# A change to a kernel

A Trainium2 kernel in Tile for eight cores. Each change is traced through the code before it is run; then its result is given, and at the end why.

## The inputs

From the reference program:

~~~python
D_MODEL = 1024
BATCH = 1
SEQ = 256
DEPTH = 1
DEC_BATCH = 1
DEC_SEQ = 1024
PAST_LEN = 128
N_GROUPS = 4
D_POOL = D_MODEL
D_CONV = D_MODEL
D_FNET = D_MODEL
G_POOL = D_POOL // N_GROUPS
G_FNET = D_FNET // N_GROUPS
POOL_WINDOWS = (2, 4, 8, 16)
CONV_WIDTH = 31
CONV_PAD = CONV_WIDTH // 2
D_FF = 4 * D_MODEL
D_PLE = 256
N_BRANCH = 3
D_IN = D_POOL + 2 * D_CONV + D_FNET + N_BRANCH * D_MODEL
SPLITS = (D_POOL, D_POOL + 2 * D_CONV, D_POOL + 2 * D_CONV + D_FNET)
EPS = 1e-6
kernel_name = "hybrid_pool_conv_fourier_encoder"
_first_inputs = setup_float32
_narrow_inputs = setup_float32
~~~

The reference program's inputs, by name, type and shape, before any split over the cores:

~~~text
x_prompt: bfloat16 [1, 256, 1024]
x_sample: bfloat16 [1, 1024, 1024]
p_prompt: bfloat16 [1, 1, 256, 256]
p_sample: bfloat16 [1, 1, 1024, 256]
norm_mix_g: bfloat16 [1, 1024]
w_in: bfloat16 [1, 1024, 7168]
b_gate: bfloat16 [1, 3072]
pool_w: bfloat16 [1, 4, 256, 256]
pool_scale: bfloat16 [1, 1024]
conv_w: bfloat16 [1, 31, 1024]
conv_b: bfloat16 [1, 1024]
conv_ln_g: bfloat16 [1, 1024]
conv_ln_b: bfloat16 [1, 1024]
conv_out_w: bfloat16 [1, 1024, 1024]
fnet_w: bfloat16 [1, 4, 256, 256]
w_o: bfloat16 [1, 1024, 1024]
norm_ff_g: bfloat16 [1, 1024]
w_ff1: bfloat16 [1, 1024, 4096]
w_ff2: bfloat16 [1, 4096, 1024]
norm_ple_g: bfloat16 [1, 1024]
w_ple_gate: bfloat16 [1, 1024, 1024]
w_ple_proj: bfloat16 [1, 256, 1024]
final_norm_g: bfloat16 [1024]
~~~

## The kernel

This version passes the check below.

~~~python
import numpy as np
import ml_dtypes
from concourse import mybir
import concourse.bass as bass
BF = mybir.dt.bfloat16
F32 = mybir.dt.float32
ACTF = mybir.ActivationFunctionType
ALU = mybir.AluOpType
A8 = ("core_a", "core_b", "hbm")
GROUPS = [list(range(8))]
EPS = 1e-6
NS, NP = 1024, 256
SPLITS = [(0, 112), (112, 160)]
def input_shard_spec():
    return {
        "p_prompt": (None, None, A8, None),
        "p_sample": (None, None, A8, None),
        "conv_w": (None, None, A8),
        "conv_b": (None, A8),
        "fnet_w": (None, ("core_a", "core_b"), None, None),
    }
def _tables():
    bf = ml_dtypes.bfloat16
    ident = np.zeros((128, 160), np.float32)
    ident[np.arange(128), np.arange(128)] = 1.0
    ident[np.arange(128), 128 + np.arange(128) % 32] = 1.0
    c = np.arange(256)
    ang = 2 * np.pi * ((c[:, None] * c[None, :]) % 256) / 256
    chan = np.stack([np.cos(ang), np.sin(ang)], axis=1) / 16.0
    def seq(n):
        half = n // 2
        t = np.arange(half)
        per = []
        for h in range(2):
            k = 2 * np.arange(half) + h
            a = 2 * np.pi * ((t[:, None] * k[None, :]) % n) / n
            per.append(np.stack([np.cos(a), -np.sin(a)], axis=1) / np.sqrt(n))
        return np.stack(per)
    core = np.zeros((8, 40), np.float32)
    for p in range(8):
        g, h = p // 2, p % 2
        w = 2 << g
        core[p, 0] = 1.0 / w
        core[p, 1] = 1.0 if h == 0 else -1.0
        t = np.arange(16)
        lo = np.maximum(t - w // 2, 0)
        core[p, 8:16] = (w / (t + w // 2 - 1 - lo + 1))[:8]
        e = np.arange(8)
        hi = np.minimum(e + w // 2 - 1, 7)
        core[p, 16:24] = w / (hi - (e - w // 2) + 1)
    return (ident.astype(bf), chan.astype(bf), seq(NS).astype(bf), seq(NP).astype(bf), core)
I32 = mybir.dt.int32
ET = mybir.EngineType
def kernel(tc, ins, outs):
    nc = tc.nc
    V, S, T, G = nc.vector, nc.scalar, nc.tensor, nc.gpsimd
    pid = nc.partition_id()
    grp, par = pid >> 1, pid & 1
    wh = nc.s_assert_within(1 << grp, 1, 8)
    t_id, t_chan, t_seq_s, t_seq_p, t_core = _tables()
    c_id = nc.inline_tensor(t_id, name="c_ident")
    c_chan = nc.inline_tensor(t_chan, name="c_chan")
    c_ss = nc.inline_tensor(t_seq_s, name="c_seqs")
    c_sp = nc.inline_tensor(t_seq_p, name="c_seqp")
    c_core = nc.inline_tensor(t_core, name="c_core")
    w_in = ins["w_in"][0]
    w_in_k = w_in.rearrange("(k p) n -> p k n", p=128)
    xs_d, xp_d = ins["x_sample"][0], ins["x_prompt"][0]
    SY = mybir.DependencyInfo(mybir.DependencyClass.Sync, mybir.DependencyReason.DATA)
    issued = []
    DEPTH = 3
    with (
        tc.manual_schedule(engines={ET.PE, ET.Activation, ET.DVE, ET.SP, ET.Pool}),
        tc.sbuf_pool(name="const", bufs=1) as cst,
        tc.sbuf_pool(name="wstream", bufs=8) as wst,
        tc.psum_pool(name="ps", bufs=6) as psp,
        tc.psum_pool(name="pst", bufs=2) as pst,
        tc.sbuf_pool(name="persist", bufs=1) as per,
    ):
        def load(out, src, throttle=True):
            i = nc.sync.dma_start(out=out, in_=src)
            if throttle:
                if len(issued) >= DEPTH:
                    tc.add_manual_dep(i.ins, issued[-DEPTH].ins.name, SY, reason="bounded prefetch")
                issued.append(i)
            return i
        idm = cst.tile([128, 160], BF, name="idm")
        ident = idm[:, 0:128]
        rowsA = cst.tile([40, 128], BF, name="rowsA")
        rowsB = cst.tile([64, 128], BF, name="rowsB")
        corec = cst.tile([128, 40], F32, name="corec")
        warm = cst.tile([128, 2], F32, name="warm")
        epsm = cst.tile([128, 4], F32, name="epsm")
        onesm = cst.tile([128, 128], BF, name="onesm")
        r8 = lambda name: ins[name][0].rearrange("(k p) -> k p", p=128)
        G.dma_start(out=idm[:], in_=c_id[:])
        S.dma_start(out=rowsA[0:8, :], in_=r8("norm_mix_g"))
        G.dma_start(out=rowsA[8:39, :], in_=ins["conv_w"][0])
        G.dma_start(out=rowsA[39:40, :], in_=ins["conv_b"][:])
        G.dma_start(out=corec[:], in_=c_core[bass.ds(pid, 1), :].broadcast_to([128, 40]))
        V.memset(warm[:], 0.0)
        S.activation(warm[:, 1:2], warm[:, 0:1], ACTF.Sigmoid)
        G.memset(epsm[:], -0.5)
        G.memset(onesm[:], 1.0 / 1024)
        chunks = {}
        def wload(key, src, pool=None, name="wchunk"):
            t = (pool or wst).tile([128, 8, 512], BF, name=name)
            for h in range(2):
                load(t[:, 4 * h:4 * h + 4, :], src[:, 4 * h:4 * h + 4, :])
            chunks[key] = t
        hT = per.tile([128, 8, 160], F32, name="hT")
        xg = per.tile([128, 8, 160], BF, name="xg")
        gates = per.tile([128, 24, 160], BF, name="gates")
        ppj = per.tile([128, 8, 160], BF, name="ppj")
        vA = per.tile([128, 40], F32, name="vA")
        vB = per.tile([128, 64], F32, name="vB")
        pT = per.tile([128, 2, 160], BF, name="pT")
        ppw = per.tile([128, 2, 1024], BF, name="ppw")
        plw = per.tile([128, 4, 2, 256], BF, name="plw")
        poolR = per.tile([128, 8, 160], BF, name="poolR")
        convR = per.tile([128, 8, 160], BF, name="convR")
        fR = per.tile([128, 8, 2, 80], BF, name="fR")
        vg = lambda k: vA[:, k:k + 1]
        vb = lambda i: vB[:, i:i + 1]
        kview = lambda name: ins[name][0].rearrange("(k p) n -> p k n", p=128)
        def gate_tiles(ms):
            for m3 in range(0, len(ms), 3):
                grp3 = ms[m3:m3 + 3]
                ps = psp.tile([128, 3, 160], F32, name="mm")
                for q, m in enumerate(grp3):
                    w = chunks[("g", m // 4)]
                    for k in range(8):
                        T.matmul(ps[:, q, :], lhsT=w[:, k, (m % 4) * 128:(m % 4) * 128 + 128], rhs=xg[:, k, :], start=(k == 0), stop=(k == 7))
                    S.activation(gates[:, m, :], ps[:, q, :], ACTF.Sigmoid, bias=vb(m))
        with tc.sbuf_pool(name="stage1", bufs=1) as s1:
            wfn = s1.tile([128, 8, 256], BF, name="wfn")
            wmix = s1.tile([128, 8, 3, 128], BF, name="wmix")
            xT = s1.tile([128, 8, 1280], BF, name="xT")
            xf = s1.tile([128, 8, 640], BF, name="xf")
            xq = [wst.tile([128, 4, 1024], BF, name="wchunk") for _ in range(3)]
            xt = [xq[i // 4][:, i % 4, :] for i in range(12)]
            fw = s1.tile([128, 2, 256], BF, name="fw")
            chm = s1.tile([128, 2, 2, 256], BF, name="chm")
            tsp = s1.tile([128, 2, 128], BF, name="tsp")
            tss = s1.tile([128, 4, 2, 512], BF, name="tss")
            po_s = s1.tile([128, 256], BF, name="po_s")
            po_p = s1.tile([32, 256], BF, name="po_p")
            poolS = s1.tile([128, 8, 160], BF, name="poolS")
            convS = s1.tile([128, 8, 160], BF, name="convS")
            fS = s1.tile([128, 8, 2, 80], BF, name="fS")
            def xload(i):
                src = xs_d[i * 128:(i + 1) * 128, :] if i < 8 else xp_d[(i - 8) * 128:(i - 7) * 128, :]
                load(xt[i], src, False)
            def mload(a):
                load(wmix[:, :, a, :], w_in_k[:, :, bass.ds((1024, 2048, 0)[a] + pid * 128, 128)], False)
            for i in range(4):
                xload(i)
            mload(1)
            mload(0)
            for i in range(4, 10):
                xload(i)
            mload(2)
            load(wfn[:], w_in_k[:, :, bass.ds(3072 + grp * 256, 256)])
            xo_s, xo_p = xt[10], xq[2][0:32, 3, :]
            load(xo_s, xs_d[bass.ds(pid * 128, 128), :])
            load(xo_p, xp_d[bass.ds(pid * 32, 32), :])
            for (r0, name, n) in ((0, "b_gate", 24), (24, "pool_scale", 8), (32, "conv_ln_g", 8), (40, "conv_ln_b", 8), (48, "norm_ff_g", 8), (56, "norm_ple_g", 8)):
                load(rowsB[r0:r0 + n, :], r8(name), False)
            load(fw[:], ins["fnet_w"][0, 0].rearrange("(k p) n -> p k n", p=128))
            load(chm[:], c_chan[:].rearrange("(k p) s n -> p k s n", p=128))
            load(po_s[:], ins["p_sample"][0, 0])
            load(po_p[:], ins["p_prompt"][0, 0])
            load(tss[:], c_ss[bass.ds(par, 1)][0].rearrange("(k p) s n -> p k s n", p=128))
            load(tsp[:], c_sp[bass.ds(par, 1)][0])
            for m in (4, 5, 0, 1, 2, 3):
                wload(("g", m), w_in_k[:, :, 4096 + m * 512:4096 + (m + 1) * 512])
            load(plw[:], ins["pool_w"][0].rearrange("g (k p) n -> p g k n", p=128))
            load(ppw[:], ins["w_ple_proj"][0].rearrange("(k p) n -> p k n", p=128))
            for m in range(2):
                wload(("co", m), kview("conv_out_w")[:, :, m * 512:(m + 1) * 512])
            for m in range(2):
                wload(("wo", m), kview("w_o")[:, :, m * 512:(m + 1) * 512])
            ss = s1.tile([128, 10], F32, name="ss")
            rs = s1.tile([128, 10], F32, name="rs")
            junk = s1.tile([128, 1024], BF, name="junk")
            sig = s1.tile([128, 1280], BF, name="sig")
            vpad = s1.tile([128, 1360], BF, name="vpad")
            upad = s1.tile([128, 1313], BF, name="upad")
            csum = s1.tile([128, 1313], F32, name="csum")
            mch = s1.tile([128, 2, 512], BF, name="mch")
            uf = s1.tile([128, 2, 640], BF, name="uf")
            vf = s1.tile([128, 5, 512], BF, name="vf")
            wp = s1.tile([128, 4, 8], BF, name="wp")
            dw = s1.tile([128, 32, 32], BF, name="dw")
            dd = s1.tile([128, 1280], F32, name="dd")
            RW = 1328
            rep = [s1.tile([128, RW], BF, name="rep%d" % r) for r in range(4)]
            def sq(i):
                S.activation(junk[:], xt[i], ACTF.Square, accum_out=ss[:, i:i + 1])
            def rsq(i, n):
                G.tensor_scalar(out=ss[:, i:i + n], in0=ss[:, i:i + n], scalar1=1.0 / 1024, scalar2=EPS, op0=ALU.mult, op1=ALU.add)
                G.tensor_tensor(out=rs[:, i:i + n], in0=ss[:, i:i + n], in1=epsm[:, 0:n], op=ALU.pow)
            def xmul(i):
                V.tensor_scalar(out=xt[i], in0=xt[i], scalar1=rs[:, i:i + 1], scalar2=None, op0=ALU.mult)
            tps = {}
            def xtr(i):
                tp = pst.tile([128, 8, 128], BF, name="tp")
                for k in range(8):
                    T.transpose(tp[:, k, :], xt[i][:, k * 128:(k + 1) * 128], ident)
                tps[i] = tp
            def xev(i):
                V.tensor_copy(xT[:, :, i * 128:(i + 1) * 128], tps.pop(i)[:])
            def mscale(a):
                for k in range(8):
                    G.tensor_scalar(out=wmix[:, k, a, :], in0=wmix[:, k, a, :], scalar1=vg(k), scalar2=None, op0=ALU.mult)
            def flip(i1, c0):
                S.activation(xf[:, :, c0:c0 + 128], xT[:, :, i1 * 128:(i1 + 1) * 128], ACTF.Copy, scale=corec[:, 1:2])
            def fold(i0, c0):
                G.tensor_tensor(out=xf[:, :, c0:c0 + 128], in0=xf[:, :, c0:c0 + 128], in1=xT[:, :, i0 * 128:(i0 + 1) * 128], op=ALU.add)
            def stage1(a, c0, n):
                ps = psp.tile([128, 512], F32, name="mm")
                for k in range(8):
                    T.matmul(ps[:, :n], lhsT=wmix[:, k, a, :], rhs=xT[:, k, c0:c0 + n], start=(k == 0), stop=(k == 7))
                return ps
            def fproj(c0, n):
                for cb in range(2):
                    ps = psp.tile([128, 512], F32, name="mm")
                    for k in range(8):
                        T.matmul(ps[:, :n], lhsT=wfn[:, k, cb * 128:(cb + 1) * 128], rhs=xf[:, k, c0:c0 + n], start=(k == 0), stop=(k == 7))
                    S.copy(uf[:, cb, c0:c0 + n], ps[:, :n])
            def repc(eng, r, j):
                d, s_ = rep[r][32 * j:32 * j + 32, :], vpad[32 * r:32 * r + 32, 8 * j:8 * j + RW]
                (S.copy if eng is S else eng.tensor_copy)(d, s_)
            vp = pst.tile([128, 128], BF, name="tp")
            T.transpose(vp[:, 0:40], rowsA[:], ident[:40, :40])
            V.tensor_copy(vA[:], vp[:, 0:40])
            V.memset(wp[:], 0.0)
            for r in range(4):
                for j in range(4):
                    nt = min(8, 31 - 8 * j)
                    V.tensor_copy(wp[32 * j:32 * j + 32, r, 0:nt], vA[32 * r:32 * r + 32, 8 + 8 * j:8 + 8 * j + nt])
            for (t, a, b) in ((vpad, 0, 15), (vpad, 1039, 1054), (vpad, 1310, 1360), (upad, 0, 9), (upad, 1033, 1049), (upad, 1305, 1313)):
                G.memset(t[:, a:b], 0.0)
            for i in range(10):
                sq(i)
            rsq(0, 2)
            mscale(1)
            rsq(2, 2)
            mscale(0)
            xmul(0)
            xtr(0)
            xmul(1)
            xtr(1)
            V.tensor_tensor(out=dw[:], in0=wp[:].rearrange("p r i -> p (r i)").unsqueeze(2).broadcast_to([128, 32, 32]),
                            in1=idm[:, 128:160].unsqueeze(1).broadcast_to([128, 32, 32]), op=ALU.mult)
            xev(0)
            xmul(2)
            xtr(2)
            xev(1)
            xmul(3)
            xtr(3)
            xev(2)
            rsq(4, 2)
            rsq(6, 2)
            xmul(4)
            xev(3)
            pg0 = stage1(1, 0, 512)
            xmul(5)
            xtr(4)
            xev(4)
            xtr(5)
            pa0 = stage1(0, 0, 512)
            xmul(6)
            xev(5)
            xtr(6)
            xmul(7)
            xev(6)
            xtr(7)
            xev(7)
            S.activation(sig[:, 0:512], pg0[:], ACTF.Sigmoid)
            V.tensor_tensor(out=vpad[:, 15:527], in0=pa0[:], in1=sig[:, 0:512], op=ALU.mult)
            rsq(8, 2)
            xmul(8)
            xmul(9)
            pg1 = stage1(1, 512, 512)
            xtr(8)
            xtr(9)
            xev(8)
            xev(9)
            pa1 = stage1(0, 512, 512)
            S.activation(sig[:, 512:1024], pg1[:], ACTF.Sigmoid)
            for i in range(4):
                flip(i + 4, 128 * i)
                fold(i, 128 * i)
                if i == 0:
                    mscale(2)
            for k in range(8):
                G.tensor_scalar(out=wfn[:, k, :], in0=wfn[:, k, :], scalar1=vg(k), scalar2=None, op0=ALU.mult)
            flip(9, 512)
            fold(8, 512)
            pg2 = stage1(1, 1024, 256)
            S.activation(sig[:, 1024:1280], pg2[:, :256], ACTF.Sigmoid)
            pa2 = stage1(0, 1024, 256)
            V.tensor_tensor(out=vpad[:, 527:1039], in0=pa1[:], in1=sig[:, 512:1024], op=ALU.mult)
            V.tensor_tensor(out=vpad[:, 1054:1310], in0=pa2[:, :256], in1=sig[:, 1024:1280], op=ALU.mult)
            for (d0, n, c0) in ((0, 128, pid * 128), (128, 32, pid * 32 + 1024)):
                G.tensor_tensor(out=xg[:, :, d0:d0 + n], in0=xT[:, :, bass.ds(c0, n)], in1=vA[:, 0:8].unsqueeze(2).broadcast_to([128, 8, n]), op=ALU.mult)
            pu0 = stage1(2, 0, 512)
            S.copy(upad[:, 9:521], pu0[:])
            repc(S, 3, 3)
            pu1 = stage1(2, 512, 512)
            S.copy(upad[:, 521:1033], pu1[:])
            pu2 = stage1(2, 1024, 256)
            S.copy(upad[:, 1049:1305], pu2[:, :256])
            repc(S, 2, 3)
            for r in range(4):
                for j in range(4):
                    if (r, j) not in ((3, 3), (2, 3)):
                        repc(V, r, j)
            for cb in range(2):
                pm = psp.tile([128, 512], F32, name="mm")
                for s in range(2):
                    for kb in range(2):
                        T.matmul(pm[:, s * 256:(s + 1) * 256], lhsT=chm[:, kb, s, cb * 128:(cb + 1) * 128], rhs=fw[:, kb, :],
                                 start=(kb == 0), stop=(kb == 1))
                S.copy(mch[:, cb, :], pm[:])
            fproj(0, 512)
            fproj(512, 128)
            V.tensor_tensor_scan(out=csum[:], data0=upad[:], data1=upad[:], initial=0.0, op0=ALU.add, op1=ALU.bypass)
            for (c0, n, base) in ((0, 1024, 9), (1024, 256, 1049)):
                V.tensor_tensor(out=dd[:, c0:c0 + n], in0=csum[:, bass.ds(wh + (base - 1), n)],
                                in1=csum[:, bass.ds((base - 1) - wh, n)], op=ALU.subtract)
                V.tensor_tensor(out=dd[:, c0:c0 + 8], in0=dd[:, c0:c0 + 8], in1=corec[:, 8:16], op=ALU.mult)
                V.tensor_tensor(out=dd[:, c0 + n - 8:c0 + n], in0=dd[:, c0 + n - 8:c0 + n], in1=corec[:, 16:24], op=ALU.mult)
                td = n // 8
                o0 = 0 if c0 == 0 else 128
                V.scalar_tensor_tensor(out=poolS[:, :, o0:o0 + td], in0=dd[:, c0:c0 + n].rearrange("p (j t) -> p j t", t=td),
                                       scalar=corec[:, 0:1], in1=upad[:, base:base + n].rearrange("p (j t) -> p j t", t=td),
                                       op0=ALU.mult, op1=ALU.subtract)
            with tc.collective(replica_groups=GROUPS, shared_outs=[poolR[:], convR[:], fR[:]], sems=3) as cc:
                def send(i, dst, src):
                    return cc.remote_dma_broadcast_einops(dst, src, remote_sem=cc.sems[i], rearrange="R p S f -> S p R f")
                i0 = send(0, poolR[:], poolS[:])
                for (b0, n) in ((0, 512), (512, 512), (1039, 256)):
                    ps = psp.tile([128, 512], F32, name="mm")
                    for i in range(8):
                        for r in range(4):
                            T.matmul(ps[32 * r:32 * r + 32, :n], lhsT=dw[:, r * 8 + i, :], rhs=rep[r][:, b0 + i:b0 + i + n],
                                     start=(i == 0), stop=(i == 7), tile_position=(0, 32 * r))
                    if n == 512:
                        j0 = b0 // 128
                        S.activation(convS[:, j0:j0 + 4, 0:128], ps[:].rearrange("p (j t) -> p j t", t=128), ACTF.Identity, bias=vA[:, 39:40])
                    else:
                        S.activation(convS[:, :, 128:160], ps[:, :256].rearrange("p (j t) -> p j t", t=32), ACTF.Identity, bias=vA[:, 39:40])
                i1 = send(1, convR[:], convS[:])
                for tb in range(5):
                    ps = psp.tile([128, 512], F32, name="mm")
                    for cb in range(2):
                        T.matmul(ps[:], lhsT=uf[:, cb, tb * 128:(tb + 1) * 128], rhs=mch[:, cb, :], start=(cb == 0), stop=(cb == 1))
                    if tb % 2 == 0:
                        V.tensor_copy(vf[:, tb, :], ps[:])
                    else:
                        S.copy(vf[:, tb, :], ps[:])
                tp = pst.tile([128, 8, 128], BF, name="tp")
                for k in range(8):
                    T.transpose(tp[:, k, :], xo_s[:, k * 128:(k + 1) * 128], ident)
                S.copy(hT[:, :, 0:128], tp[:])
                tp = pst.tile([128, 8, 128], BF, name="tp")
                for k in range(8):
                    T.transpose(tp[:, k, :32], xo_p[:, k * 128:(k + 1) * 128], ident[:32, :32])
                S.copy(hT[:, :, 128:160], tp[:, :, :32])
                for cb in range(2):
                    ps = psp.tile([128, 512], F32, name="mm")
                    for tb in range(4):
                        for s in range(2):
                            T.matmul(ps[:], lhsT=vf[:, tb, s * 256 + cb * 128:s * 256 + cb * 128 + 128], rhs=tss[:, tb, s, :],
                                     start=(tb == 0 and s == 0), stop=(tb == 3 and s == 1))
                    V.tensor_copy(fS[:, :, cb, 0:64], ps[:].rearrange("p (j t) -> p j t", t=64))
                    pq = psp.tile([128, 512], F32, name="mm")
                    for s in range(2):
                        T.matmul(pq[:, :128], lhsT=vf[:, 4, s * 256 + cb * 128:s * 256 + cb * 128 + 128], rhs=tsp[:, s, :],
                                 start=(s == 0), stop=(s == 1))
                    S.copy(fS[:, :, cb, 64:80], pq[:, :128].rearrange("p (j t) -> p j t", t=16))
                fl = "p r c t -> p r (c t)"
                i2 = send(2, fR[:].rearrange(fl), fS[:].rearrange(fl))
                cc.wait_inc(cc.sems[1], i1, acquire=[convR[:]])
                cc.wait_inc(cc.sems[0], i0, acquire=[poolR[:]])
                cc.wait_inc(cc.sems[2], i2, acquire=[fR[:]])
            vp = pst.tile([128, 128], BF, name="tp")
            T.transpose(vp[:, 0:64], rowsB[:], ident[:64, :64])
            S.copy(vB[:], vp[:, 0:64])
            tp = pst.tile([128, 8, 128], BF, name="tp")
            for k in range(2):
                T.transpose(tp[:, k, :], po_s[:, k * 128:(k + 1) * 128], ident)
                T.transpose(tp[:, 2 + k, :32], po_p[:, k * 128:(k + 1) * 128], ident[:32, :32])
            S.copy(pT[:, :, 0:128], tp[:, 0:2, :])
            S.copy(pT[:, :, 128:160], tp[:, 2:4, :32])
            gate_tiles(list(range(16, 24)))
        GM = ((0, 3), (3, 3), (6, 2))
        def rsqrt(pool, x, src, n, tag):
            V.tensor_scalar(out=x, in0=src, scalar1=EPS, scalar2=None, op0=ALU.add)
            y = pool.tile([128, n], F32, name="rq_y" + tag)
            u = pool.tile([128, n], F32, name="rq_u" + tag)
            V.tensor_scalar(out=y[:].bitcast(I32), in0=x.bitcast(I32), scalar1=1, scalar2=None, op0=ALU.logical_shift_right)
            V.tensor_scalar(out=y[:].bitcast(I32), in0=y[:].bitcast(I32), scalar1=-1.0, scalar2=float(0x5F3759DF), op0=ALU.mult, op1=ALU.add)
            for it in range(3):
                V.scalar_tensor_tensor(out=u[:], in0=y[:], scalar=-0.5, in1=y[:], op0=ALU.mult, op1=ALU.mult)
                V.tensor_tensor(out=u[:], in0=u[:], in1=x, op=ALU.mult)
                V.scalar_tensor_tensor(out=x if it == 2 else y[:], in0=u[:], scalar=1.5, in1=y[:], op0=ALU.add, op1=ALU.mult)
        def bc(ap, n, m):
            return ap.unsqueeze(1).broadcast_to([128, m, n])
        with tc.sbuf_pool(name="stage2", bufs=1, reuse_waits="tile") as sb:
          hg = sb.tile([128, 8, 160], BF, name="hg")
          hid = sb.tile([128, 32, 160], BF, name="hid")
          gfin = sb.tile([128, 1024], BF, name="gfin")
          with tc.sbuf_pool(name="stage2a", bufs=1, reuse_waits="tile") as s2:
            for m in range(8):
                wload(("f1", m), kview("w_ff1")[:, :, m * 512:(m + 1) * 512])
            w2v = ins["w_ff2"][0].rearrange("(g k p) n -> g p k n", p=128, k=8)
            for half in range(2):
                for kg in range(4):
                    wload(("f2", half, kg), w2v[kg][:, :, half * 512:(half + 1) * 512])
                if half == 0:
                    for m in range(2):
                        wload(("pg", m), kview("w_ple_gate")[:, :, m * 512:(m + 1) * 512], sb, "pg%d" % m)
                    load(gfin[:], ins["final_norm_g"][:].unsqueeze(0).broadcast_to([128, 1024]))
            xc = s2.tile([128, 8, 160], BF, name="xc")
            mean = s2.tile([128, 160], F32, name="mean")
            sq1 = s2.tile([128, 8, 160], BF, name="sq1")
            sl = s2.tile([128, 8, 160], BF, name="sl")
            rstd = s2.tile([128, 160], F32, name="rstd")
            t0 = s2.tile([128, 8, 160], BF, name="t0")
            t1 = s2.tile([128, 8, 160], BF, name="t1")
            t2 = s2.tile([128, 8, 160], BF, name="t2")
            mrg = s2.tile([128, 8, 160], BF, name="mrg")
            sq2 = s2.tile([128, 8, 160], BF, name="sq2")
            pm = psp.tile([128, 160], F32, name="mm")
            for k in range(8):
                T.matmul(pm[:], lhsT=onesm[:], rhs=convR[:, k, :], start=(k == 0), stop=(k == 7))
            V.tensor_copy(mean[:], pm[:])
            V.tensor_tensor(out=xc[:], in0=convR[:], in1=bc(mean[:], 160, 8), op=ALU.subtract)
            V.tensor_tensor(out=sq1[:], in0=xc[:], in1=xc[:], op=ALU.mult)
            gate_tiles(list(range(0, 6)))
            pv = psp.tile([128, 160], F32, name="mm")
            for k in range(8):
                T.matmul(pv[:], lhsT=onesm[:], rhs=sq1[:, k, :], start=(k == 0), stop=(k == 7))
            rsqrt(s2, rstd[:], pv[:], 160, "a")
            V.tensor_tensor(out=xc[:], in0=xc[:], in1=bc(rstd[:], 160, 8), op=ALU.mult)
            for cb in range(2):
                for h in range(2):
                    fr = fR[:].rearrange("p (g h) c t -> p h c g t", h=2)[:, h, cb]
                    gg = gates[:, 16:24, :].rearrange("p (g c) t -> p c g t", c=2)[:, cb]
                    oo = t1[:].rearrange("p (g c) t -> p c g t", c=2)[:, cb]
                    for (a, b, u, v) in ((0, 128, 0, 64), (128, 160, 64, 80)):
                        G.tensor_tensor(out=oo[:, :, a:b].rearrange("p g (t h) -> p h g t", h=2)[:, h],
                                        in0=gg[:, :, a:b].rearrange("p g (t h) -> p h g t", h=2)[:, h], in1=fr[:, :, u:v], op=ALU.mult)
            gate_tiles(list(range(6, 12)))
            for k in range(8):
                S.activation(sl[:, k, :], xc[:, k, :], ACTF.Sigmoid, bias=vb(40 + k), scale=vb(32 + k))
                V.tensor_scalar(out=xc[:, k, :], in0=xc[:, k, :], scalar1=vb(32 + k), scalar2=vb(40 + k), op0=ALU.mult, op1=ALU.add)
            gate_tiles(list(range(12, 16)))
            for h in range(2):
                V.tensor_tensor(out=sl[:, 4 * h:4 * h + 4, :], in0=sl[:, 4 * h:4 * h + 4, :], in1=xc[:, 4 * h:4 * h + 4, :], op=ALU.mult)
            for (m0, nm) in GM:
                ps = psp.tile([128, 3, 160], F32, name="mm")
                for q in range(nm):
                    m = m0 + q
                    for cb in range(2):
                        T.matmul(ps[:, q, :], lhsT=plw[:, m // 2, cb, (m % 2) * 128:(m % 2) * 128 + 128], rhs=poolR[:, (m // 2) * 2 + cb, :],
                                 start=(cb == 0), stop=(cb == 1))
                    V.scalar_tensor_tensor(out=t0[:, m, :], in0=ps[:, q, :], scalar=vb(24 + m), in1=gates[:, m, :], op0=ALU.mult, op1=ALU.mult)
            V.tensor_tensor(out=t0[:], in0=t0[:], in1=t1[:], op=ALU.add)
            def dense(groups, key, rhs, evac):
                m0, nm = groups[0]
                pss = [psp.tile([128, 3, 160], F32, name="mm") for _ in range(nm)]
                def mm(ps, q, m, k):
                    w = chunks[(key, m // 4)]
                    T.matmul(ps[:, q, :], lhsT=w[:, k, (m % 4) * 128:(m % 4) * 128 + 128], rhs=rhs[:, k, :], start=(k == 0), stop=(k == 7))
                for k in range(8):
                    for q in range(nm):
                        mm(pss[q], 0, m0 + q, k)
                for q in range(nm):
                    evac(m0 + q, 1, pss[q])
                for (m0, nm) in groups[1:]:
                    ps = psp.tile([128, 3, 160], F32, name="mm")
                    for q in range(nm):
                        for k in range(8):
                            mm(ps, q, m0 + q, k)
                    evac(m0, nm, ps)
            def ev_co(m0, nm, ps):
                V.tensor_tensor(out=t2[:, m0:m0 + nm, :], in0=ps[:, 0:nm, :], in1=gates[:, 8 + m0:8 + m0 + nm, :], op=ALU.mult)
                V.tensor_tensor(out=mrg[:, m0:m0 + nm, :], in0=t2[:, m0:m0 + nm, :], in1=t0[:, m0:m0 + nm, :], op=ALU.add)
            dense(GM, "co", sl, ev_co)
            for (m0, nm) in GM:
                ps = psp.tile([128, 3, 160], F32, name="mm")
                for q in range(nm):
                    for k in range(2):
                        T.matmul(ps[:, q, :], lhsT=ppw[:, k, (m0 + q) * 128:(m0 + q + 1) * 128], rhs=pT[:, k, :], start=(k == 0), stop=(k == 1))
                S.copy(ppj[:, m0:m0 + nm, :], ps[:, 0:nm, :])
            def ev_wo(m0, nm, ps):
                V.tensor_tensor(out=hT[:, m0:m0 + nm, :], in0=ps[:, 0:nm, :], in1=hT[:, m0:m0 + nm, :], op=ALU.add)
                for m in range(m0, m0 + nm):
                    V.tensor_scalar(out=hg[:, m, :], in0=hT[:, m, :], scalar1=vb(48 + m), scalar2=None, op0=ALU.mult)
                S.activation(sq2[:, m0:m0 + nm, :], hT[:, m0:m0 + nm, :], ACTF.Square)
            dense(GM, "wo", mrg, ev_wo)
            pr = pst.tile([128, 160], F32, name="tp")
            r2 = sb.tile([128, 160], F32, name="r2")
            def ev_f1(m0, nm, ps):
                rl = sb.tile([128, 3, 160], BF, name="rl%d" % (m0 % 2))
                S.activation(rl[:, 0:nm, :], ps[:, 0:nm, :], ACTF.Relu)
                V.tensor_tensor(out=hid[:, m0:m0 + nm, :], in0=rl[:, 0:nm, :], in1=rl[:, 0:nm, :], op=ALU.mult)
                if m0 == 0:
                    for m in range(8):
                        T.matmul(pr[:], lhsT=onesm[:], rhs=sq2[:, m, :], start=(m == 0), stop=(m == 7))
                    V.tensor_scalar(out=r2[:], in0=pr[:], scalar1=EPS, scalar2=None, op0=ALU.add)
                    V.reciprocal(r2[:], r2[:])
            dense([(m0, min(3, 32 - m0)) for m0 in range(0, 32, 3)], "f1", hg, ev_f1)
          with tc.sbuf_pool(name="stage2b", bufs=1, reuse_waits="tile") as s3:
            st_ = {}
            for si, (c0, c1) in enumerate(SPLITS):
                n = c1 - c0
                d = dict(n=n, c0=c0, c1=c1)
                for nm_, dt_ in (("hg3", BF), ("sq3", BF), ("tmp", F32), ("h3", BF), ("sq4", BF), ("pg", F32)):
                    d[nm_] = s3.tile([128, 8, n], dt_, name="%s_%d" % (nm_, si))
                d["r3"] = s3.tile([128, n], F32, name="r3_%d" % si)
                d["rf"] = s3.tile([128, 1], F32, name="rf_%d" % si)
                d["ob"] = s3.tile([n, 1024], BF, name="ob_%d" % si)
                d["oa"] = s3.tile([n, 8, 1024], BF, name="oa_%d" % si)
                st_[si] = d
            def ff2(si, half):
                d = st_[si]
                n, c0, c1 = d["n"], d["c0"], d["c1"]
                ps = psp.tile([128, 4, n], F32, name="mm")
                for q in range(4):
                    for k in range(32):
                        w = chunks[("f2", half, k // 8)]
                        T.matmul(ps[:, q, :], lhsT=w[:, k % 8, q * 128:(q + 1) * 128], rhs=hid[:, k, c0:c1], start=(k == 0), stop=(k == 31))
                ms = slice(half * 4, half * 4 + 4)
                V.tensor_tensor(out=d["tmp"][:, ms, :], in0=ps[:], in1=bc(r2[:, c0:c1], n, 4), op=ALU.mult)
                V.tensor_tensor(out=hT[:, ms, c0:c1], in0=d["tmp"][:, ms, :], in1=hT[:, ms, c0:c1], op=ALU.add)
                S.activation(d["sq3"][:, ms, :], hT[:, ms, c0:c1], ACTF.Square)
                for m in range(half * 4, half * 4 + 4):
                    V.tensor_scalar(out=d["hg3"][:, m, :], in0=hT[:, m, c0:c1], scalar1=vb(56 + m), scalar2=None, op0=ALU.mult)
            def norm3(si):
                d = st_[si]
                pr = psp.tile([128, d["n"]], F32, name="mm")
                for m in range(8):
                    T.matmul(pr[:], lhsT=onesm[:], rhs=d["sq3"][:, m, :], start=(m == 0), stop=(m == 7))
                rsqrt(s3, d["r3"][:], pr[:], d["n"], "b%d" % si)
            def ple(si, half):
                d = st_[si]
                n, c0, c1 = d["n"], d["c0"], d["c1"]
                ms = slice(half * 4, half * 4 + 4)
                ps = psp.tile([128, 4, n], F32, name="mm")
                w = chunks[("pg", half)]
                for q in range(4):
                    for k in range(8):
                        T.matmul(ps[:, q, :], lhsT=w[:, k, q * 128:(q + 1) * 128], rhs=d["hg3"][:, k, :], start=(k == 0), stop=(k == 7))
                pg = d["pg"]
                V.tensor_tensor(out=pg[:, ms, :], in0=ps[:], in1=bc(d["r3"][:], n, 4), op=ALU.mult)
                S.activation(pg[:, ms, :], pg[:, ms, :], ACTF.Sigmoid)
            def ple2(si, half):
                d = st_[si]
                n, c0, c1 = d["n"], d["c0"], d["c1"]
                ms = slice(half * 4, half * 4 + 4)
                pg = d["pg"]
                V.tensor_tensor(out=pg[:, ms, :], in0=pg[:, ms, :], in1=ppj[:, ms, c0:c1], op=ALU.mult)
                V.tensor_tensor(out=d["h3"][:, ms, :], in0=pg[:, ms, :], in1=hT[:, ms, c0:c1], op=ALU.add)
                S.activation(d["sq4"][:, ms, :], d["h3"][:, ms, :], ACTF.Square)
            def fin(si):
                d = st_[si]
                n, c0, c1 = d["n"], d["c0"], d["c1"]
                st = psp.tile([128, 1], F32, name="mm")
                otp = pst.tile([128, 8, 128], BF, name="tp")
                for m in range(8):
                    T.transpose(otp[:n, m, :], d["h3"][:, m, :], ident)
                for m in range(8):
                    T.matmul(st[:n, :], lhsT=d["sq4"][:, m, :], rhs=onesm[:, 0:1], start=(m == 0), stop=(m == 7))
                rf, ob, oa = d["rf"], d["ob"], d["oa"]
                V.tensor_scalar(out=rf[:n, :], in0=st[:n, :], scalar1=EPS, scalar2=None, op0=ALU.add)
                G.tensor_tensor(out=rf[:n, :], in0=rf[:n, :], in1=epsm[:n, 0:1], op=ALU.pow)
                V.scalar_tensor_tensor(out=ob[:], in0=otp[:n].rearrange("p k f -> p (k f)"), scalar=rf[:n, :], in1=gfin[:n, :], op0=ALU.mult, op1=ALU.mult)
                with tc.collective(replica_groups=GROUPS, shared_outs=[oa[:]], sems=1) as cc:
                    inc = cc.remote_dma_broadcast_einops(oa[:], ob[:], remote_sem=cc.sems[0], repeat="R p f -> S p R f")
                    cc.wait_inc(cc.sems[0], inc, acquire=[oa[:]])
                osv = outs[1][0].rearrange("(r q) d -> q r d", q=128)
                opv = outs[0][0].rearrange("(r q) d -> q r d", q=32)
                se = min(c1, 128)
                if c0 < se:
                    nc.sync.dma_start(out=osv[c0:se], in_=oa[0:se - c0])
                if c1 > 128:
                    b = max(c0, 128)
                    nc.scalar.dma_start(out=opv[b - 128:c1 - 128], in_=oa[b - c0:n])
            ff2(0, 0)
            ff2(0, 1)
            ff2(1, 0)
            norm3(0)
            ple(0, 0)
            ple(0, 1)
            ple2(0, 0)
            ple2(0, 1)
            ff2(1, 1)
            fin(0)
            norm3(1)
            ple(1, 0)
            ple2(1, 0)
            ple(1, 1)
            ple2(1, 1)
            fin(1)
~~~

## The check

Each version is built for the chip and then run in the instruction-level simulator with its race detector on. The run must end, and the outputs must be finite and agree with the reference within bounds. A version can fail by a data race, a semaphore race, a deadlock, NaN or inf, wrong values, a read of memory that it has not written, or a refusal by the build. The simulator fills memory that was never written with NaN and refuses most reads of bytes that still belong to an earlier tile. Tile gives a tile its slot at its first write; tiles of one tag take their slots in the order in which the code first writes them, while other ready work may be reordered; a deadlock over slots is found when the kernel is built.

## Change 1, to the kernel above

~~~diff
--- before.py
+++ after.py
@@ -68,7 +68,7 @@
     xs_d, xp_d = ins["x_sample"][0], ins["x_prompt"][0]
     SY = mybir.DependencyInfo(mybir.DependencyClass.Sync, mybir.DependencyReason.DATA)
     issued = []
-    DEPTH = 3
+    DEPTH = 4
     with (
         tc.manual_schedule(engines={ET.PE, ET.Activation, ET.DVE, ET.SP, ET.Pool}),
         tc.sbuf_pool(name="const", bufs=1) as cst,
@@ -77,7 +77,7 @@
         tc.psum_pool(name="pst", bufs=2) as pst,
         tc.sbuf_pool(name="persist", bufs=1) as per,
     ):
-        def load(out, src, throttle=True):
+        def load(out, src, throttle=False):
             i = nc.sync.dma_start(out=out, in_=src)
             if throttle:
                 if len(issued) >= DEPTH:
@@ -106,7 +106,7 @@
         def wload(key, src, pool=None, name="wchunk"):
             t = (pool or wst).tile([128, 8, 512], BF, name=name)
             for h in range(2):
-                load(t[:, 4 * h:4 * h + 4, :], src[:, 4 * h:4 * h + 4, :])
+                load(t[:, 4 * h:4 * h + 4, :], src[:, 4 * h:4 * h + 4, :], True)
             chunks[key] = t
         hT = per.tile([128, 8, 160], F32, name="hT")
         xg = per.tile([128, 8, 160], BF, name="xg")
@@ -131,6 +131,7 @@
                     w = chunks[("g", m // 4)]
                     for k in range(8):
                         T.matmul(ps[:, q, :], lhsT=w[:, k, (m % 4) * 128:(m % 4) * 128 + 128], rhs=xg[:, k, :], start=(k == 0), stop=(k == 7))
+                for q, m in enumerate(grp3):
                     S.activation(gates[:, m, :], ps[:, q, :], ACTF.Sigmoid, bias=vb(m))
         with tc.sbuf_pool(name="stage1", bufs=1) as s1:
             wfn = s1.tile([128, 8, 256], BF, name="wfn")
@@ -209,10 +210,10 @@
                     T.transpose(tp[:, k, :], xt[i][:, k * 128:(k + 1) * 128], ident)
                 tps[i] = tp
             def xev(i):
-                V.tensor_copy(xT[:, :, i * 128:(i + 1) * 128], tps.pop(i)[:])
+                (S.copy if i in (6, 8, 9) else V.tensor_copy)(xT[:, :, i * 128:(i + 1) * 128], tps.pop(i)[:])
             def mscale(a):
                 for k in range(8):
-                    G.tensor_scalar(out=wmix[:, k, a, :], in0=wmix[:, k, a, :], scalar1=vg(k), scalar2=None, op0=ALU.mult)
+                    V.tensor_scalar(out=wmix[:, k, a, :], in0=wmix[:, k, a, :], scalar1=vg(k), scalar2=None, op0=ALU.mult)
             def flip(i1, c0):
                 S.activation(xf[:, :, c0:c0 + 128], xT[:, :, i1 * 128:(i1 + 1) * 128], ACTF.Copy, scale=corec[:, 1:2])
             def fold(i0, c0):
@@ -241,43 +242,48 @@
                     V.tensor_copy(wp[32 * j:32 * j + 32, r, 0:nt], vA[32 * r:32 * r + 32, 8 + 8 * j:8 + 8 * j + nt])
             for (t, a, b) in ((vpad, 0, 15), (vpad, 1039, 1054), (vpad, 1310, 1360), (upad, 0, 9), (upad, 1033, 1049), (upad, 1305, 1313)):
                 G.memset(t[:, a:b], 0.0)
-            for i in range(10):
+            for i in range(7):
                 sq(i)
-            rsq(0, 2)
-            mscale(1)
-            rsq(2, 2)
-            mscale(0)
+            rsq(0, 1)
+            rsq(1, 1)
+            rsq(2, 1)
+            rsq(3, 1)
             xmul(0)
             xtr(0)
             xmul(1)
             xtr(1)
-            V.tensor_tensor(out=dw[:], in0=wp[:].rearrange("p r i -> p (r i)").unsqueeze(2).broadcast_to([128, 32, 32]),
-                            in1=idm[:, 128:160].unsqueeze(1).broadcast_to([128, 32, 32]), op=ALU.mult)
             xev(0)
             xmul(2)
             xtr(2)
             xev(1)
+            mscale(1)
             xmul(3)
             xtr(3)
             xev(2)
-            rsq(4, 2)
-            rsq(6, 2)
+            xev(3)
+            mscale(0)
+            rsq(4, 1)
+            rsq(5, 1)
+            rsq(6, 1)
+            pg0 = stage1(1, 0, 512)
             xmul(4)
-            xev(3)
-            pg0 = stage1(1, 0, 512)
+            xtr(4)
             xmul(5)
-            xtr(4)
+            xtr(5)
             xev(4)
-            xtr(5)
+            xev(5)
             pa0 = stage1(0, 0, 512)
             xmul(6)
-            xev(5)
             xtr(6)
+            sq(7)
+            rsq(7, 1)
+            S.activation(sig[:, 0:512], pg0[:], ACTF.Sigmoid)
+            xev(6)
+            sq(8)
+            sq(9)
             xmul(7)
-            xev(6)
             xtr(7)
             xev(7)
-            S.activation(sig[:, 0:512], pg0[:], ACTF.Sigmoid)
             V.tensor_tensor(out=vpad[:, 15:527], in0=pa0[:], in1=sig[:, 0:512], op=ALU.mult)
             rsq(8, 2)
             xmul(8)
@@ -288,18 +294,17 @@
             xev(8)
             xev(9)
             pa1 = stage1(0, 512, 512)
+            mscale(2)
             S.activation(sig[:, 512:1024], pg1[:], ACTF.Sigmoid)
             for i in range(4):
                 flip(i + 4, 128 * i)
                 fold(i, 128 * i)
-                if i == 0:
-                    mscale(2)
             for k in range(8):
-                G.tensor_scalar(out=wfn[:, k, :], in0=wfn[:, k, :], scalar1=vg(k), scalar2=None, op0=ALU.mult)
+                V.tensor_scalar(out=wfn[:, k, :], in0=wfn[:, k, :], scalar1=vg(k), scalar2=None, op0=ALU.mult)
+            pg2 = stage1(1, 1024, 256)
+            S.activation(sig[:, 1024:1280], pg2[:, :256], ACTF.Sigmoid)
             flip(9, 512)
             fold(8, 512)
-            pg2 = stage1(1, 1024, 256)
-            S.activation(sig[:, 1024:1280], pg2[:, :256], ACTF.Sigmoid)
             pa2 = stage1(0, 1024, 256)
             V.tensor_tensor(out=vpad[:, 527:1039], in0=pa1[:], in1=sig[:, 512:1024], op=ALU.mult)
             V.tensor_tensor(out=vpad[:, 1054:1310], in0=pa2[:, :256], in1=sig[:, 1024:1280], op=ALU.mult)
@@ -317,6 +322,8 @@
                 for j in range(4):
                     if (r, j) not in ((3, 3), (2, 3)):
                         repc(V, r, j)
+            V.tensor_tensor(out=dw[:], in0=wp[:].rearrange("p r i -> p (r i)").unsqueeze(2).broadcast_to([128, 32, 32]),
+                            in1=idm[:, 128:160].unsqueeze(1).broadcast_to([128, 32, 32]), op=ALU.mult)
             for cb in range(2):
                 pm = psp.tile([128, 512], F32, name="mm")
                 for s in range(2):
@@ -468,6 +475,8 @@
                     for cb in range(2):
                         T.matmul(ps[:, q, :], lhsT=plw[:, m // 2, cb, (m % 2) * 128:(m % 2) * 128 + 128], rhs=poolR[:, (m // 2) * 2 + cb, :],
                                  start=(cb == 0), stop=(cb == 1))
+                for q in range(nm):
+                    m = m0 + q
                     V.scalar_tensor_tensor(out=t0[:, m, :], in0=ps[:, q, :], scalar=vb(24 + m), in1=gates[:, m, :], op0=ALU.mult, op1=ALU.mult)
             V.tensor_tensor(out=t0[:], in0=t0[:], in1=t1[:], op=ALU.add)
             def dense(groups, key, rhs, evac):
~~~

### Trace

**Step 1. The hunks.**
- `DEPTH` goes from 3 to 4: the distance of the manual dependencies between throttled loads.
- `load` defaults to unthrottled. Only `wload` passes `True`, as the third positional argument.
- `gate_tiles`: the sigmoids move behind all matmuls of a three-part PSUM tile (tag `mm`).
- `xev`: tiles 6, 8 and 9 are copied on ScalarE (PSUM tag `tp`, SBUF `xT`).
- `mscale` moves from GpSimd to VectorE (`wmix`, `vA`).
- The opening of stage 1 is reordered: `sq(7)` to `sq(9)` come later, `rsq` works on single columns, `mscale(1)`, `mscale(0)`, `pg0` and the sigmoid of `pg0` move, and the `dw` product leaves.
- `mscale(2)` moves ahead of the second sigmoid, `wfn` scaling goes to VectorE, and `flip(9, 512)` and `fold(8, 512)` go behind `pg2`.
- `dw` is now formed after the `repc` loop.
- The pool projection evacuates `ps` after all of its matmuls.

**Step 2. The throttle.** Could a load lose an order it needs? The manual edge carries the reason "bounded prefetch". Data order comes from tile accesses: `fw`, `chm`, `tss`, `plw`, `ppw`, `rowsB`, `xo_s` and `gfin` are each read through the tile that was loaded. The first four throttled loads (both halves of g4 and g5) get no edge. The fifth, g0's first half, waits for `issued[-4]`, g4's first half. A middle trip, co0's first half, waits for the first half two chunks back, g2. The last, second half of f2 (1,3), waits for the second half of (1,1). Every edge points backwards on the same SP queue, so no cycle arises from it. More loads are in flight, each writing its own bytes. The Trainium skill warns that DMAs sharing a semaphore in flight can satisfy a wait early; the semaphores here are all generated by Tile, and the code already issued ten `xload`s and three `mload`s without throttle. How lanes are assigned is not printed.

**Step 3. Slots of `wchunk`.** The pool has 8 slots. `xq` takes three, and g4, g5, g0, g1, g2 take five. g3 needs a release: `xq[0]`, last touched by `sq(0..3)`, `xmul(0..3)` and `xtr(0..3)`. Does any of these need an SP load behind g3? They need only the `xload`s, the identity (GpSimd queue) and `rs`. co0 waits for `xq[1]`, freed by `xtr(7)`, which needs `rs` column 7. That comes from `sq(7)`, a ScalarE instruction whose predecessors are traced below. co1 waits for `xq[2]`, freed by the transposes of `xo_s` and `xo_p` within the collective. The convolution, `fproj` and the `mch` product ahead of them need `wfn`, `fw` and `chm`, all issued before g4. No wait on SP depends on a later SP load.

**Step 4. `tp` slots and engine queues.** There are two slots. `vp` takes one, `xtr(0)` the second, and `xtr(1)` waits for the `vA` copy.

The orders in the new code are:
- PE: `vp`, 0, 1, 2, 3, `pg0`, 4, 5, `pa0`, 6, 7, `pg1`, 8, 9, `pa1`.
- VectorE: `vA`, `wp`, xmul 0, xmul 1, xev 0, xmul 2, xev 1, mscale(1), xmul 3, xev 2, xev 3, mscale(0), xmul 4, xmul 5, xev 4, xev 5, xmul 6, xmul 7, xev 7, then the first `vpad` product.
- ScalarE: sq 0 to 6, sq 7, sigmoid of `pg0`, xev 6, sq 8, sq 9, xev 8, xev 9.
- GpSimd: rsq 0 to 6, rsq 7, rsq(8, 2).

First trip: `xtr(2)` needs the slot of `xtr(0)`, freed by `xev(0)`, which stands ahead of `xmul(2)`. Middle trip: `xtr(4)` and `xtr(5)` need `xev(2)` and `xev(3)`, both ahead of `xmul(4)`. `xtr(6)` needs `xev(4)`, ahead of `xmul(6)`. `xtr(7)` needs `xev(5)` and `xmul(7)`; the latter needs `rsq(7, 1)`, hence `sq(7)`, which stands before the sigmoid and so cannot be held by it. Last trips: `xtr(8)` needs `xev(6)` on ScalarE, behind the sigmoid of `pg0`; `pg0` precedes `xtr(4)` on PE. `xtr(9)` needs `xev(7)`. `xmul(8)` needs `sq(8)` and `sq(9)`, behind `xev(6)`, which needs only `xmul(6)`. Each edge goes to an earlier line, so the queues drain.

**Step 5. Values in the reordered part.** Does `pg0` read an unscaled `wmix` or an unfilled `xT`? `stage1(1, 0, 512)` reads columns 0 to 511, written by `xev(0)` to `xev(3)`, all four above it, and `mscale(1)` is above it as well. `pa0` has `mscale(0)` above. `pg1` reads 512 to 1023: `xev(4)`, `xev(5)`, ScalarE's `xev(6)` and `xev(7)` all precede. `pg2` reads 1024 to 1279 after `xev(8)` and `xev(9)`. `pu0` follows `mscale(2)`. Each scale runs once. `sq(i)` still precedes `xmul(i)` for 7, 8 and 9, so the sums of squares see raw rows. Column coverage of `rsq` is 0 to 7 singly and 8 to 9 together: ten columns, once each; `epsm[:, 0:1]` lies within its four.

**Step 6. Operand legality.** VectorE scaling takes bf16 SBUF data in place with `vg(k)`, an fp32 `[128, 1]` operand; the skill page on VectorE allows such a scalar at its own dtype. Input and output name the same elements exactly, so there is no shifted overlap, and all start at partition 0. ScalarE's `xev` reads bf16 PSUM and writes bf16 SBUF; the PSUM skill page lets ScalarE read any dtype at element alignment. `S.copy` takes the same positional pair as `S.copy(hT[:, :, 0:128], tp[:])`.

**Step 7. PSUM groups.** In `gate_tiles` the tile is 3 x 160 x 4 = 1920 bytes, one bank. Does the `start` of q = 1 spoil q = 0? It clears bits over the bank, not data, and group q = 0 has already ended at k = 7. Part q = 1 then overwrites its own columns. Reading after all groups sees finished sums. The groups 16-18, 19-21 and 22-23 each have their own sigmoids, with `ps` and `grp3` from the same trip. The pool loop recomputes `m = m0 + q` in its second loop, so `t0`, `vb(24 + m)` and `gates` keep their index; the last group (6, 2) touches 6 and 7. Moving the readers back removes bank alternation rather than adding any.

**Step 8. Remaining moves.** `mm` has six slots: `pg0`, `pa0`, `pg1`, `pa1`, `pg2`, `pa2`. `pu0` waits for `pg0`, freed by a sigmoid far above. `pm` and `fproj` follow the `pu` copies on ScalarE. `flip(9, 512)` behind the sigmoid of `pg2` delays only `fold(8, 512)` and `fproj(512, 128)`, both later. `wfn` is scaled before `fproj(0, 512)`. `dw` reads `wp`, untouched since its fill, and the convolution matmuls that read `dw` come inside the collective, below it. No tile grows and none is added, so space is unchanged.

**Step 9. Weighing.** No fault was met. The riskiest new access is `xev(6)` on ScalarE, which frees a `tp` slot for `xtr(8)` from a queue also carrying `sq(7)`; the placing of `sq(7)` and `rsq(7, 1)` ahead of the `pg0` sigmoid and of `xmul(7)` closes it. The residual doubt is the larger number of loads in flight, whose semaphores are not printed. The forecast is that the version should pass.

Verdict before the run: it passes the check (chance of passing: 88 in 100).

### Result

The version passed the check.

## Why change 1 passed

A near version read memory that it had not written, or went out of bounds:

~~~text
concourse.bass_interp.WorkerFailure: Worker process crashed during simulation: 1 (exit code 1), 2 (exit code 1), 3 (exit code 1), 4 (exit code 1), 5 (exit code 1), 6 (exit code 1), 7 (exit code 1), 8 (exit code 1)
Worker 1 raised RuntimeError: Attempt to read data for sbuf tensor ss_240 (id: 51) accessed memory that's uninitialized
(The other workers' errors are in this exception's `raised`, and on stderr.)
~~~

From that version to this one:

~~~diff
--- before.py
+++ after.py
@@ -266,5 +266,4 @@
             rsq(5, 1)
             rsq(6, 1)
-            rsq(7, 1)
             pg0 = stage1(1, 0, 512)
             xmul(4)
@@ -278,4 +277,5 @@
             xtr(6)
             sq(7)
+            rsq(7, 1)
             S.activation(sig[:, 0:512], pg0[:], ACTF.Sigmoid)
             xev(6)
~~~

The riskiest spot is column 7 of `ss`. The unchanged kernel ran `for i in range(10): sq(i)` ahead of every `rsq`, so all ten columns were written before any read. This change stops that loop at `range(7)`, so the first write of column 7, by `sq(7)` with `accum_out=ss[:, i:i + 1]`, now comes after `xtr(6)`; `rsq` only reads that column and rewrites it in place.

The line that keeps it right is `rsq(7, 1)` directly after `sq(7)`. Its first instruction reads `ss[:, 7:8]`. In Tile, dependencies follow the traced accesses, so a read written after its writer waits for it, here GpSimd on ScalarE. A read written before its writer has nothing to wait for.

The near version shows this: it differs only in having `rsq(7, 1)` after `rsq(6, 1)`, ahead of `sq(7)`. All eight workers crashed, and worker 1 reports a read of uninitialized memory in `ss_240`. The message names no column or instruction. The pair is `rsq(7, 1)` and `sq(7)`, since the message names `ss`, only that line moved, and the version with it moved passes.

The other splits hold the same way: `rsq(0, 1)` to `rsq(6, 1)` follow the loop, `sq(8)` and `sq(9)` precede `rsq(8, 2)`, and each `xmul(i)` follows its `rsq`. The rule comes from the code and the message.

On a chip. No chip run of this version is shown, and a pass in the simulator leaves that open.

The trace in hindsight. The forecast was right. Step 4 decided it, listing `sq(7)` before `rsq(7, 1)`, but only for slots and queue order. No step asked whether each `rsq` column was written before its read; step 5 counted ten columns and checked `sq` against `xmul`. Step 9 likewise names a deadlock risk over `tp`.

Step 3 is false in "They need only the `xload`s, the identity": `xmul(3)` also stands behind `mscale(1)` on VectorE, which needs `mload(1)` and `vA`, both issued earlier. Step 8 is false in "delays only `fold(8, 512)` and `fproj(512, 128)`": the `xg` products stand behind that fold on GpSimd. Step 4 is false in "which needs only `xmul(6)`": `xev(6)` needs `xtr(6)`, which also waits for the slot freed by `xev(4)` and stands behind `pa0` on PE, and on ScalarE it stands behind `sq(7)` and the sigmoid of `pg0`; all of these are earlier lines, so the conclusion holds.

The pass settles, for the simulator, the doubt of steps 2 and 9 about unprinted load semaphores.

To carry over. When statistics written column by column are split and some writers move later, check for each column that its writer stands above its first reader in the code, besides checking that the queues drain.
